# A change to a kernel

A Trainium2 kernel in raw Bass. Each change is traced through the code before it is run; then its result is given, and at the end why.

## The inputs

From the reference program:

~~~python
D_MODEL = 2048
BATCH = 1
SEQ = 256
DEPTH = 1
MIX_WIDTH = D_MODEL
POOL_WIDTH = MIX_WIDTH // 2
RWKV_WIDTH = MIX_WIDTH - POOL_WIDTH
POOL_WINDOWS = (2, 4, 8, 16)
N_POOL_GROUPS = len(POOL_WINDOWS)
POOL_GROUP = POOL_WIDTH // N_POOL_GROUPS
HEAD_SIZE = 64
N_RWKV_HEADS = RWKV_WIDTH // HEAD_SIZE
D_DECAY_LORA = 64
D_AAA_LORA = 64
D_MV_LORA = 32
D_GATE_LORA = 160
D_FF = 4 * D_MODEL
D_PLE = 256
NORM_EPS = 1e-6
GN_EPS = 64e-5
SHIFT_WIDTH = 3 * RWKV_WIDTH + D_DECAY_LORA + D_AAA_LORA + D_GATE_LORA
IN_WIDTH = POOL_WIDTH + SHIFT_WIDTH
GLA_HEADS = 4
GLA_DK = D_MODEL // 16
GLA_DV = D_MODEL // 8
GLA_GATE_RANK = 16
GLA_GATE_TAU = 16.0
GLA_CHUNK = 64
CONV_WIDTH = 4
NSA_HEADS = 8
NSA_KV_HEADS = 2
NSA_GROUP = NSA_HEADS // NSA_KV_HEADS
NSA_HEAD_DIM = 128
CMP_BLOCK = 32
CMP_STRIDE = 16
CMP_HIDDEN = 128
SEL_BLOCK = 64
SEL_TOPK = 16
WINDOW = 512
Q_BLOCK = 128
D_FF_2 = -(-8 * D_MODEL // (3 * 256)) * 256
EPS = 1e-6
NEG = -1e30
GLA_QK = GLA_HEADS * GLA_DK
def setup_inputs(seed=0):
    out = dict(first_inputs(seed))
    for name, value in second_inputs(seed + 1).items():
        if name != "x":
            out[name + "_2"] = value
    return out
def setup_inputs(seed=0):
    import zlib
    import numpy as np
    out = dict(_drawn_inputs(seed))
    spreads = {}
    factors = {'attn_norm': 3.089,
     'k_k': 6.054,
     'gn_g': 6.863,
     'gn_b': 6.575,
     'mlp_norm': 2.685,
     'ple_norm': 174.383,
     'attn_norm_g_2': 4.241,
     'gla_gate_w2_2': 3.24,
     'gla_gate_b_2': 64.0,
     'gla_norm_g_2': 6.719,
     'nsa_q_norm_g_2': 8.0,
     'nsa_kc_norm_g_2': 200.0,
     'nsa_ks_norm_g_2': 26.646,
     'nsa_kw_norm_g_2': 23.585,
     'cmp_k_pos_2': 8.0,
     'cmp_v_pos_2': 22.983,
     'ffn_norm_g_2': 12.669}
    for name, (base, spread) in spreads.items():
        noise = np.random.default_rng([zlib.crc32(name.encode()), seed]).standard_normal(out[name].shape)
        drawn = base * np.exp(spread * noise) if base else spread * noise
        out[name] = __import__('jax').numpy.asarray(drawn.astype(out[name].dtype))
    for name, factor in factors.items():
        out[name] = (out[name] * factor).astype(out[name].dtype)
    return out
~~~

## The kernel

This version passes the check below. Parts that the changes do not touch are left out, as marked.

~~~python
from contextlib import ExitStack
import numpy as np
import concourse.bass as bass
from concourse import mybir
F32 = mybir.dt.float32
ALU = mybir.AluOpType
ACT = mybir.ActivationFunctionType
AX = mybir.AxisListType.X
P = 128
T = 256
TT = T // P
D = 2048
KT = D // P
# ... lines 14 to 59 left out
    parts, at = constants(), 0
# ... lines 61 to 76 left out
SIGNALS = """
    w_used const_loaded zeroed rows_loaded norm_turned waup_loaded gup_loaded y_ready x_loaded sum_step
    out_stored w_low x_low rms_placed side_turned z_copied x1_low in_low head_sums wa_ready kk_squared head_acts
# ... lines 80 to 87 left out
    w_high x0_loaded x1_loaded n1_dve n1_act x1_high in_high wag_shifted lc_ready sd_ready gn_var gn_root
# ... lines 89 to 93 left out
def build(nc, inp, consts, out):
    ctx = ExitStack()
    places = {}
    def sbuf(name, shape, *r32_places):
        t = ctx.enter_context(nc.sbuf_tensor(name, shape, F32))
        at = nc.sbuf_base - 4 * int(np.prod(shape[1:]))
        places[name] = [(c, n, nc.alloc_sbuf_tensor_at(f"{name}_r{c}", [P, n], mybir.dt.float32r, offset=at + 4 * c))
                        for c, n in r32_places]
        return t
    def r32(ap, early=False):
        end = ap.offset + sum((n - 1) * step for step, n in list(ap.ap)[1:])
        known = places[ap.tensor.name]
        if ap.tensor.name == "arena":
            known = known[-EARLY:] if early else known[:-EARLY]
        for c, n, t in known:
            if c <= ap.offset and end < c + n:
                return bass.AP(tensor=t, offset=ap.offset - c, ap=[[n, P]] + [list(d) for d in ap.ap][1:])
    def high_of(ap, early=False):
        return r32(ap, early).bitcast(F32)
    xs = sbuf("xs", [P, TT, D])
    actT = sbuf("actT", [P, KT, T], (0, KT * T))
    ring = sbuf("ring", [P, 2, KT * CW], *((2048 * j, 2048) for j in range(8)))
# ... lines 116 to 125 stand in the diff
    R32_AT += [(SWL_AT, 56 * KT)]
    R32_AT += [(at // 8 * 8, n + 8) for at, n in ((Z_AT, 2048), (GA_AT, 2048))]
    EARLY = 2
    arena = sbuf("arena", [P, NA], *R32_AT)
    PS = ctx.enter_context(nc.psum_tensor("PS", [P, 8, 512], F32))
    S = {n: ctx.enter_context(nc.semaphore(n)) for n in SIGNALS.split()}
    def con(name):
        at, n = CONST_AT[name]
        return cst[:, at:at + n]
    def col(name, i=0):
        return pcol[:, COL[name] + i:COL[name] + i + 1]
    def split(v, dims):
        if len(dims) == 2:
            return v.rearrange("p (a b) -> p a b", a=dims[0])
        if len(dims) == 3:
            return v.rearrange("p (a b c) -> p a b c", a=dims[0], b=dims[1])
        if len(dims) == 4:
            return v.rearrange("p (a b c d) -> p a b c d", a=dims[0], b=dims[1], c=dims[2])
        return v
    def area(at, *dims):
        n = int(np.prod(dims))
        assert at + n <= NA, (at, dims)
        return split(arena[:, at:at + n], dims)
# ... lines 149 to 160 left out
    def unit_at(s, j):
        return ring[:, s, 2048 * j:2048 * (j + 1)]
    def half_at(s, q):
        return ring[:, s, 1024 * q:1024 * (q + 1)]
    def slot(s):
        return ring[:, s, :].rearrange("p (k n) -> p k n", k=KT)
    LO, HI = slice(0, C), slice(C, P)
    HALF = [LO, HI]
    ss, ms, sq, rs = (small[:, 2 * i:2 * i + 2] for i in range(4))
    gnm, gnv, gns = (small[:, 8 + 16 * i:24 + 16 * i] for i in range(3))
# ... lines 171 to 182 left out
    wag = area(AR_AT, KT, 288)
# ... lines 184 to 191 left out
    XH1, XL1 = ([unit_at(0, 2 * i + h).rearrange("p (k t) -> p k t", k=8) for h in range(2)] for i in range(2))
# ... lines 193 to 200 left out
    omu = small[:, 8:32]
# ... lines 202 to 208 left out
    bonus = zr
    Ytok = area(16 * ZW, TT, RW)
    waup = xflat[:, 0:RW]
    PW = T + 16
    ZP = xflat[:, RW:RW + HM * PW].rearrange("p (m t) -> p m t", m=HM)
    PB = [xflat[:, RW + HM * PW + i * PW:RW + HM * PW + (i + 1) * PW] for i in range(2)]
    SD = [area(SD_AT, HM, C), ring[:, 1, 0:HM * C].rearrange("p (m i) -> p m i", m=HM)]
    DIF = VM
    GT = area(B + 2048, HM, T)
    XN1 = area(B, TT, D)
    gain1 = small[:, 64:80]
    RB1 = area(AR_AT + 5632, T)
    chunk_sums = small[:, 56:64].rearrange("p (t c) -> p t c", t=TT)
    gain4 = small[:, 64:80]
    scaled_sums = small[:, 80:88].rearrange("p (t c) -> p t c", t=TT)
    rs_fin, rs_n4, rs_sq, rs_gate, rs_n5, scaled_ss = (small[:, 88 + 2 * i:90 + 2 * i] for i in range(6))
    SQ_AT = 26000
    square_out = area(SQ_AT, CW)
    diagonal = area(SQ_AT, TT, P)
    RB = con("levels")[:, 0:T]
    frow = area(25088, P)[0:16]
# ... lines 230 to 236 stand in the diff
    RQ = [area(8240 + 1024 * b, 4, T) for b in range(2)]
    pproj = area(8240, 4, 2, CW)
    ptok = area(AR_AT + 8192, TT, 256)
    pT = area(AR_AT + 8192, 2, T)
    fing = area(8240, 4, CW)
    TOK = {"n2": (HTH, HTL), "n3": (HTH, HTL), "n4": (XH, actT), "n5": (XH, HTL)}
    GC = 16 * (T + 3)
    ZG = area(0, 16, T + 3)
    LB = area(0, GH, T)
    WD = [area(1024 + 1024 * i, GH, T) for i in range(2)]
    Q1 = area(3072, GH, T)
    VTOK = area(0, TT, RW)
    KTOK = area(2048, TT, GH, GDK)
    GOQ = area(HTL_AT, 16, T)
    CV = area(GC + 4096, 16, T)
    OT = area(GC + 4096, TT, RW)
    XC = [area(10288 + 992 * i, CB, 31) for i in range(2)]
    actf = actT[:, :, :].rearrange("p k t -> p (k t)")
    gate_sb = split(actf[:, 3072:4096], (TT, CW))
    LRG, gates = area(16432, T), area(16688, TT, 24)
    LR = LRG[0:16]
    MX, SM, WT = (area(16736 + 48 * i, TT, 3, NH) for i in range(3))
    QSQ, KSQ = area(HTL_AT, 8, T), area(GC + 4096, 4, T)
# ... lines 260 to 263 left out
    SWH, SW = area(24064, KT, SWM), area(SWL_AT, KT, SWM)
# ... lines 265 to 269 left out
    GDEC = small[:, 8:8 + GH * NCH].rearrange("p (h c) -> p h c", h=GH)
# ... lines 271 to 280 left out
    PSW = [area(HIW_AT, 2, NH, P), area(XH_AT, 2, NH, T)]
# ... lines 282 to 285 left out
    HIO = [area(at, 1024) for at in (18944, 19968, HTL_AT, HTL_AT + 1024)]
# ... lines 287 to 291 left out
    def wcols(name, c0, n=CW, k0=0, nk=KT):
        return W[name].rearrange("(k p) n -> p k n", p=P)[:, k0:k0 + nk, c0:c0 + n]
    N_WAG, N_KRV, N_POOL, N_SMALL, N_OUT, N_F1, N_GATE = 0, 1, 7, 9, 10, 14, 46
    N_GLA, N_KCVC, N_KSVS, N_KWVW, N_GOQ, N_CMP, N_OUT2, N_REST2, N_F2, N_END = 50, 54, 55, 56, 57, 61, 62, 64, 66, 104
    F1_PARTS = 4
    F2_PARTS, F2_GROUPS = 3, 3
    F2_LAST = FF2 // CW - F2_PARTS * F2_GROUPS
    F2_N = 2 * F2_GROUPS + 4
    UNITS = {4: (0, 1, 2, 3), 3: (0, 1, 2), 2: (0, 2)}
    def used(n, i=None, per=2, unit=4):
        v = 4 * n + unit
        return v if i is None else i * (4 * per) + v
    def split_count(n, j, i=None, per=2):
# ... lines 305 to 307 left out
        return v if i is None else i * (4 * per) + v
# ... lines 309 to 311 left out
    def counts(units, j):
        q = units.index(j)
        return (units[q + 1] if q + 1 < len(units) else 4) - j
# ... lines 315 to 322 left out
    def _(sp):
        def load(n, dsts, srcs, i=None, per=2):
            for h in range(2):
                if n >= 2:
                    whole = n - 2 in (N_POOL, N_POOL + 1, N_SMALL)
                    sp.wait_ge(S["w_used"], used(n - 2, i, per, 4 if whole else 2 * (h + 1)))
                sp.dma_start(dsts[h], srcs[h]).then_inc(S[f"w_loaded{2 * (n % 2) + h}"], 16)
        def k_halves(n, name, c0, nc=CW, k0=0, nk=KT // 2, i=None, per=2, step=0, k_step=0):
# ... lines 331 to 340 left out
            load(n, dsts, srcs, i, per)
        def column_halves(n, name, c0, i=None, per=2, step=0):
            w = W[name].rearrange("(k p) n -> p k n", p=P)
            dsts, srcs = [], []
            for h in range(2):
                at = c0 + h * CW // 2
                dsts.append(ring[:, n % 2, 4096 * h:4096 * (h + 1)].rearrange("p (k n) -> p k n", k=KT))
                srcs.append(w[:, :, slice(at, at + CW // 2) if i is None else slice(i * step + at, i * step + at + CW // 2)])
            load(n, dsts, srcs, i, per)
# ... lines 350 to 360 left out
        for t, rows in enumerate(ROWS):
            at = 0
            for name, n in rows:
# ... lines 364 to 366 left out
                elif name == "mu_tail":
                    dst, src = prow[at:at + 1, t, 0:32], W["mu_shift"][26 * P:].unsqueeze(0)
                elif name == "r_k":
                    src = W["r_k"].rearrange("(r e) c -> r (e c)", e=2)
                elif name == "gla_conv_w_2":
# ... lines 372 to 376 left out
        def unit_load(n, j):
            if n > N_KRV:
                sp.wait_ge(S["w_used"], used(n - 1, unit=j + 1))
# ... lines 380 to 385 left out
            sp.dma_start(unit_at(1, j).rearrange("p (k n) -> p k n", k=8 if n < N_POOL else KT), src)\
# ... lines 387 to 389 left out
        sp.wait_ge(S["norm_turned"], KT // 2)
# ... lines 391 to 396 left out
        sp.wait_ge(S["w_used"], used(N_POOL + 1, unit=2))
        sp.dma_start(gup, W["g_up"][0:P]).then_inc(S["gup_loaded"], 16)
        sp.dma_start(gup2, W["g_up"][P:]).then_inc(S["gup_loaded"], 16)
        sp.wait_ge(S["w_used"], used(N_POOL + 1, unit=3))
# ... lines 401 to 403 left out
        sp.wait_ge(S["w_used"], used(N_SMALL))
        sp.dma_start(xs[:], xin).then_inc(S["x_loaded"], 16)
        for n in range(N_OUT + 1, N_F1):
            k_halves(n, "w_out", CW * (n - N_OUT))
        for i in range(F1_PARTS):
            for c in range(4):
                column_halves(N_F1 + c, "w_ffn_up", CW * c, i, 8, 4 * CW)
            for g in range(4):
                k_halves(N_F1 + 4 + g, "w_ffn_down", CW * g, i=i, per=8, k_step=KT)
        load_loop(N_GATE, 4, "w_ple_gate", 0)
        for i in range(2):
            for j in range(2):
                column_halves(N_GLA + j, "w_in_2", j * CW, i, step=2 * CW)
# ... lines 417 to 422 left out
        for n in range(N_OUT2, N_F2):
# ... lines 424 to 426 left out
        def ffn2_part(n, c0, groups, i=None):
            for m in range(groups):
                for j, name in enumerate(("w_gate_2", "w_up_2")):
                    column_halves(n + 2 * m + j, name, c0 + m * CW, i, F2_N, F2_GROUPS * CW)
            for g in range(4):
                k_halves(n + 2 * groups + g, "w_down_2", CW * g, k0=c0 // P, nk=(8, 4) if groups == 3 else 4,
                         i=i, per=F2_N, k_step=4 * F2_GROUPS)
        for i in range(F2_PARTS):
            ffn2_part(N_F2, 0, F2_GROUPS, i)
        ffn2_part(N_F2 + F2_PARTS * F2_N, F2_PARTS * F2_GROUPS * CW, F2_LAST)
# ... lines 437 to 441 left out
    def _(pe):
        def loaded(n, i=None):
            v = 16 * (n // 2 + 4)
            for h in range(2):
                pe.wait_ge(S[f"w_loaded{2 * (n % 2) + h}"], v if i is None else i * 16 + v)
        def rows_out(n, dst, m, k_tiles=KT, f0=0):
            for k in range(k_tiles):
                mm = pe.matmul(dst, slot(n % 2)[:, k, f0:f0 + m], actT[:, k, :], start=(k == 0), stop=(k == k_tiles - 1))
            return mm
        def chunk_rows(n, g, tiles=4):
            for f in range(tiles):
                mm = rows_out(n, half(g)[:, f, :], P, f0=f * P)
            return mm
        def three(dst, weights, tokens, first, last, early=False):
            (wh, wl), (xh, xl) = weights, tokens
            for q, (w, x) in enumerate(((wh, xh), (wh, xl), (wl, xh))):
                mm = pe.matmul(dst, r32(w, early), r32(x, early), start=first and q == 0, stop=last and q == 2)
            return mm
        def split_rows(n, g, tokens, i=None, per=2, fresh=None):
            xh, xl = tokens
            for j in range(4):
                pe.wait_ge(S["w_low"], split_count(n, j, i, per))
# ... lines 464 to 470 stand in the diff
                            pe.wait_ge(S["x_low"], XSPLIT[fresh] + 5 + k // 2)
                        c = slice(f * P, (f + 1) * P)
                        mm = three(pair[g][:, f, h * T:(h + 1) * T], (wh[:, k, c], wl[:, k, c]),
                                   (xh[:, k0 + k, :], xl[:, k0 + k, :]), k0 + k == 0, k0 + k == KT - 1)
                    if f:
                        mm.then_inc(S["w_used"], 1)
                    if fresh and j == 0 and f == (fresh == "n4"):
                        turn(fresh, 3)
        def turn(p, c):
            pe.wait_ge(S["sum_step"], CLOSES[p] + c + 1)
            banks = 2 if p == "n4" else 4
            for j in (2 * c, 2 * c + 1):
                if j >= banks:
                    pe.wait_ge(S["x_low"], XSPLIT[p] + j - banks + 1)
                for q in range(2):
                    for t in range(TT):
                        k = 2 * j + q
                        mm = pe.transpose(PS[:, 8 - banks + j % banks, q * T + t * P:q * T + (t + 1) * P],
                                          xs[:, t, k * P:(k + 1) * P], ident)
                mm.then_inc(S["norm_turned"], 1)
        def split_tokens(n, out, xh, xl, i=None, per=2, units=UNITS[4], ready=None, after=None):
            for q, j in enumerate(units):
# ... lines 493 to 499 stand in the diff
                        mm = three(out[:, t, :], (xh(x)[:, tok], xl(x)[:, tok]), (wh[:, k, :], wl[:, k, :]),
                                   x == 0, x == 4 * len(units) - 1)
                mm.then_inc(S["w_used"], counts(units, j))
                if after and q in after:
                    after[q]()
        def first_tokens():
            pe.wait_ge(S["const_loaded"], 32)
            pe.transpose(PS[:, 7, 0:16], arow, ident[0:16, 0:16]).then_inc(S["side_turned"], 1)
            for j in range(KT // 2):
                pe.wait_ge(S["x0_loaded" if j < 4 else "x1_loaded"], 16)
                if j == 7:
                    pe.wait_ge(S["n1_dve"], 1)
                for q in range(2):
                    for t in range(TT):
                        k = 2 * j + q
                        mm = pe.transpose(PS[:, j, q * T + t * P:q * T + (t + 1) * P], xs[:, t, k * P:(k + 1) * P], ident)
                mm.then_inc(S["norm_turned"], 1)
        def factors_over_rows(n):
            pe.wait_ge(S["rms_placed"], TT * (n + 1))
            for t in range(TT):
                mm = pe.matmul(PS[:, 4, t * P:(t + 1) * P], con("ones"), diagonal[:, t, :], start=True, stop=True)
# ... lines 521 to 523 left out
        def narrow(f, n):
            for k in range(KT):
# ... lines 526 to 530 left out
                mm = pe.matmul(half(0)[0:n, f, :], wag[:, k, f * P:f * P + n], actT[:, k, :], start=(k == 0), stop=(k == KT - 1))
# ... lines 532 to 540 left out
        def split_kr(n):
            pe.wait_ge(S["z_copied"], n)
            for j in range(4):
# ... lines 544 to 548 left out
                wh, wl = (a.rearrange("p (k n) -> p k n", k=8) for a in (high_at(u), unit_at(1, j)))
                for f in range(2):
                    for k in range(8):
                        c = slice(f * P, (f + 1) * P)
                        mm = three(pair[n % 2][:, f, h * T:(h + 1) * T], (wh[:, k, c], wl[:, k, c]),
                                   (XH1[j % 2][:, k, :], XL1[j % 2][:, k, :]), k0 + k == 0, k0 + k == KT - 1, True)
# ... lines 555 to 598 left out
        def pool_tile(q, half):
            u = 24 + q
            if half == 0:
# ... lines 602 to 604 left out
                elif q != 5:
                    pe.wait_ge(S["z_copied"], 7 + q if q < 5 else 8 + q)
            wh, wl = (a.rearrange("p (k n) -> p k n", k=KT) for a in (high_at(u), unit_at(1, q % 4)))
            for k in range(8 * half, 8 * half + 8):
                mm = three(PS[:, pool_bank(q), 0:T], (wh[:, k, :], wl[:, k, :]),
                           (XH1[half][:, k - 8 * half, :], XL1[half][:, k - 8 * half, :]), k == 0, k == KT - 1, True)
# ... lines 611 to 748 left out
        for i in range(F1_PARTS):
            if i == F1_PARTS - 1:
# ... lines 751 to 755 left out
            for c in range(4):
# ... lines 757 to 760 left out
                split_rows(N_F1 + c, c % 2, TOK["n2"], i, 8, fresh="n2" if i == c == 0 else None)
            for g in range(4):
# ... lines 763 to 766 left out
                if i == F1_PARTS - 1 and g == 1:
                    pe.wait_ge(S["side_copied"], 1)
                    pe.wait_ge(S["rs_ready"], 1)
                split_tokens(N_F1 + 4 + g, pair[g % 2], lambda k: XH[:, k, :], lambda k: actT[:, k, :], i, 8,
                             ready=(lambda q: pe.wait_ge(S["ffn1_low"], i * 4 + (q + 1))) if g == 0 else None,
                             after={0: lambda: turn("n3", g - 1)} if i == F1_PARTS - 1 and g else None)
# ... lines 773 to 782 left out
        for c in range(4):
            pe.wait_ge(S["sum_step"], SUM["gate"] + c - 1)
            split_tokens(N_GATE + c, pair[c % 2], lambda k: gh[:, k, :], lambda k: gl[:, k, :],
# ... lines 786 to 788 left out
        for c in range(4):
# ... lines 790 to 792 left out
            split_rows(N_GLA + c, c % 2, TOK["n4"], fresh="n4" if c == 0 else None)
            if c == 0:
                factors_over_rows(1)
        def half_unit(n, q):
            g, j, e = n % 2, q // 2, q % 2
            pe.wait_ge(S["w_low"], half_count(n, q))
            h, k0 = j // 2, j % 2 * 8 + 4 * e
            wh, wl = (a.rearrange("p (k n) -> p k n", k=4) for a in (HIH[q % 4], half_at(n % 2, q)))
            for f in range(2):
                c = slice(f * P, (f + 1) * P)
                for k in range(4):
                    dst, x = pair[g][:, f, h * T:(h + 1) * T], (XH[:, k0 + k, :], actT[:, k0 + k, :])
                    first, last = k0 + k == 0, k0 + k == KT - 1
                    if n in (N_KSVS, N_KWVW) and h == 1:
                        mm = three(dst, (x[0][:, c], x[1][:, c]), (wh[:, k, :], wl[:, k, :]), first, last)
                    else:
                        mm = three(dst, (wh[:, k, c], wl[:, k, c]), x, first, last)
            mm.then_inc(S["w_used" if e else "half_used"], 1)
        for n in range(N_KCVC, N_GOQ):
# ... lines 812 to 814 left out
            if n == N_KSVS:
                pe.wait_ge(S["w_low"], NARROW)
                for k in range(KT):
                    mm = three(PS[0:SWM, 4, 0:T], (SWH[:, k, :], SW[:, k, :]), (XH[:, k, :], actT[:, k, :]),
                               k == 0, k == KT - 1)
# ... lines 820 to 844 left out
        def gate_query(c, *units, between=None):
            n = N_GOQ + c
            for j in units:
# ... lines 848 to 964 left out
        def first_half(*qs):
            for q in qs:
# ... lines 967 to 969 left out
                pe.wait_ge(S["w_low"], half_count(n, q % 8))
# ... lines 971 to 974 left out
                wh, wl = (a.rearrange("p (k n) -> p k n", k=2) for a in (HIO[q % 4], half_at(n % 2, q % 8)))
                for k in range(2):
                    for t in range(TT):
                        x, tok = 2 * (q % 4) + k, slice(t * P, (t + 1) * P)
                        mm = three(first_sums[c][:, t, :], (XH2[:, x, tok], actT[:, x, tok]), (wh[:, k, :], wl[:, k, :]),
# ... lines 980 to 1020 left out
            for q, (s, kt) in enumerate(parts):
                g = g0 + q
                pe.wait_ge(S["pt_copied"], g + 1)
                if s == 2:
                    mm = pe.matmul(o, VCMP[:, kv, :], PTC[g % 4], start=False, stop=True)
                else:
                    mm = pe.matmul(o, VSW[:, s, kt, kv * DH:(kv + 1) * DH], PTR[g % 4], start=(q == 0), stop=False)
                mm.then_inc(S["pt_used"], 1)
                if q + 4 < len(parts):
                    turned(q + 4)
        pe.wait_ge(S["cs_read"], 2)
        pe.wait_ge(S["sum_step"], SUM["first2"] + 2)
        attention(0, 0, 8)
        attention(0, 1, 9)
        first_half(10, 11)
        attention(1, 0, 12)
        attention(1, 1, 13)
        first_half(14, 15)
        pe.wait_ge(S["att_out"], TT * KVH)
        for c in range(4):
            n = N_REST2 + c // 2
            if c >= 2:
# ... lines 1043 to 1049 stand in the diff
                        mm = three(pair[c % 2][:, t, :], (XH2[:, x, tok], actT[:, x, tok]), (wh[:, k, :], wl[:, k, :]),
                                   x == 8, x == KT - 1)
                mm.then_inc(S["w_used"], 1)
                if j % 2 == 0 and c:
                    turn("n5", c - 1)
        def ffn2_part(n, groups, silus, sums, i=None, per=F2_N):
            def at(v, step):
                return v if i is None else i * step + v
            units = UNITS[groups]
            for m in range(groups):
                if m == 0:
                    pe.wait_ge(S["sum_step"], at(sums - 1, 4))
                else:
                    pe.wait_ge(S["ffn2_scaled"], at(silus + m, F2_GROUPS))
                split_rows(n + 2 * m, 0, TOK["n5"], i, per, fresh="n5" if i == m == 0 else None)
                if i == m == 0:
                    factors_over_rows(2)
                if m == 0:
                    pe.wait_ge(S["sum_step"], at(sums, 4))
                else:
                    pe.wait_ge(S["ffn2_mul"], at(silus + m, F2_GROUPS))
                split_rows(n + 2 * m + 1, 1, TOK["n5"], i, per)
            for g in range(4):
# ... lines 1073 to 1076 left out
                split_tokens(n + 2 * groups + g, pair[g % 2], lambda k: HTH[:, k, :], lambda k: actT[:, k, :], i, per, units,
                             (lambda q: pe.wait_ge(S["ffn2_low"], at(silus + q + 1, F2_GROUPS))) if g == 0 else None)
        for i in range(F2_PARTS):
            ffn2_part(N_F2, F2_GROUPS, 0, SUM["ffn2"], i)
        ffn2_part(N_F2 + F2_PARTS * F2_N, F2_LAST, F2_PARTS * F2_GROUPS, SUM["ffn2"] + 4 * F2_PARTS)
    @block.scalar
    def _(act):
# ... lines 1084 to 1088 left out
        def copy(dst, src, scale=1.0):
            return act.activation(dst, src, ACT.Copy, scale=scale)
# ... lines 1091 to 1099 left out
        def scaled_squares(c):
            act.wait_ge(S["chunk_scaled"], c + 1)
            for t in range(TT):
                act.wait_ge(S["chunk_summed"], SUMMED["scaled"] - 8 + 2 * c + t)
                act.activation(square_out, xs[:, t, CW * c:CW * (c + 1)], ACT.Square,
                               accum_out=scaled_sums[:, t, c:c + 1]).then_inc(S["chunk_summed"], 1)
        def tokens_high(p, gain, c):
            banks = 2 if p == "n4" else 4
            for j in (2 * c, 2 * c + 1):
                act.wait_ge(S["norm_turned"], KT // 2 * NORMS[p] + j + 1)
                for q in range(2):
                    k = 2 * j + q
                    by = gain4[:, k:k + 1] if p == "n4" else col(gain, k)
                    ins = copy(r32(TOK[p][0][:, k, :]), PS[:, 8 - banks + j % banks, q * T:(q + 1) * T], by)
                ins.then_inc(S["x_high"], 1)
        def norm_chunk(p, gain, c):
            squares(p, c)
            tokens_high(p, gain, c)
        def high(n, js, i=None, per=2, units=UNITS[4], free=False):
            for j in js:
                if j % 2 == 0:
# ... lines 1121 to 1128 stand in the diff
        for j in range(1, KT // 2, 2):
            act.wait_ge(S["norm_turned"], j + 1)
            for q in range(2):
                k = 2 * j + q
                ins = copy(actT[:, k, :], PS[:, j, q * T:(q + 1) * T], gain1[:, k:k + 1])
            ins.then_inc(S["n1_act"], 1)
        act.activation(XN1[:, 0, :], xs[:, 0, :], ACT.Square, accum_out=ss[:, 0:1]).then_inc(S["chunk_summed"], 1)
        root("n1")
        for h in range(2):
            act.wait_ge(S["n1_dve"], 6 + h)
            copy(r32(XH1[h]), XN1[:, h, :].rearrange("p (k t) -> p k t", k=8)).then_inc(S["x1_high"], 1)
        def high1(n, *js):
            for j in js:
                u = 4 * (n - N_KRV) + j
                act.wait_ge(S[f"w_loaded{j}"], 16 * n)
                if high_free(u):
                    act.wait_ge(S["w_used"], high_free(u))
                copy(r32(high_at(u), True), unit_at(1, j)).then_inc(S["in_high"], 1)
        high1(1, 0, 1)
        act.wait_ge(S["side_turned"], 2)
        copy(pcol[:], PS[:, 5, 0:2 * P]).then_inc(S["z_copied"], 1)
        act.wait_ge(S["wag_shifted"], 1)
# ... lines 1151 to 1157 left out
        def z_out(n):
            act.wait_ge(S["w_used"], used(n))
            at = (8, 12, 0, 4, 16, 20)[n - N_KRV]
            for i in range(4):
                z, mu = pair[n % 2][:, i % 2, i // 2 * T:(i // 2 + 1) * T], col("mu_shift", at + i)
                copy(Z[:, at + i, 1:ZW], z, omu[:, at + i:at + i + 1])
                ins = copy((VM if at < 16 else tmp1)[:, (at + i) % 8, :], z, mu)
# ... lines 1165 to 1176 left out
        for m in range(HM):
            copy(kk[:, m, :], zk[:, m, :], col("k_k", m))
# ... lines 1179 to 1202 left out
        copy(kk.rearrange("p m t -> p (m t)"), banks4).then_inc(S["head_acts"], 1)
        high1(6, 3)
        high1(7, 0)
        for g in range(2 * (NCH - 1)):
            c, m0 = g // 2, g % 2 * 4
            act.wait_ge(S["bk_turned"], g + 1)
            copy(BKtok(c)[:, m0:m0 + 4, :], PS[:, 4 + g % 4, :].rearrange("p (m j) -> p m j", m=4)).then_inc(S["bk_copied"], 1)
        def pool_in(q):
            act.wait_ge(S["w_used"], used(N_POOL + q // 4, unit=q % 4 + 1))
            copy(ZP[:, q, 16:PW], PS[:, pool_bank(q), 0:T]).then_inc(S["z_copied"], 1)
# ... lines 1213 to 1217 left out
        for g in range(4):
            act.wait_ge(S["d_turned"], g + 1)
            copy(Di[:, 2 * g:2 * g + 2].rearrange("p m c j -> p (m c j)"), PS[:, INV[g], :]).then_inc(S["d_ready"], 1)
        def place_v(c):
            act.wait_ge(S["v_turned"], c + 1)
            for e in range(2):
                h = HALF[1 - e]
                ins = copy(UV(c)[h, :, e, :], PS[h, 4 + c, :].rearrange("p (m i) -> p m i", m=HM))
# ... lines 1226 to 1231 left out
        for e in range(2):
            copy(G[HALF[e], :, e, :, 0:C], AR[HALF[e], :, :, 0:C]).then_inc(S["at_placed"], 1)
# ... lines 1234 to 1240 left out
        def mixer_high(q):
            copy(r32(XH[:, 4 * q:4 * q + 4, :]), actT[:, 4 * q:4 * q + 4, :]).then_inc(S["mixed_high"], 1)
        def pool_scaled(h):
            act.wait_ge(S["w_used"], used(N_SMALL, unit=1 + 3 * h))
            for m in range(4 * h, 4 * h + 4):
                copy(actT[:, m, :], PS[:, m // 2, m % 2 * T:(m % 2 + 1) * T], col("pool_scale", m)).then_inc(S["pool_out"], 1)
            act.wait_ge(S["pool_out"], 4 * h + 4)
            mixer_high(h)
        def gate_out(h):
            act.wait_ge(S["w_used"], used(N_SMALL, unit=2 + h))
            copy(GT[:, 4 * h:4 * h + 4, :].rearrange("p m t -> p (m t)"), banks4[:, 1024 * h:1024 * (h + 1)])\
                .then_inc(S["gate_copied"], 1)
        for c in range(NCH):
            act.wait_ge(S["u_ready"], c + 1)
            copy(UV(c)[LO, :, 0, :], PS[LO, 1, :].rearrange("p (m i) -> p m i", m=HM)).then_inc(S["u_placed0"], 1)
            if c < 3:
                pool_in(5 + c)
            if c < NCH - 1:
                act.wait_ge(S["sd_ready"], c + 1)
                copy(UV(c + 1)[LO, :, 0, :], SD[(c + 1) % 2][LO]).then_inc(S["s_placed0"], 1)
# ... lines 1261 to 1264 left out
            elif c == 2:
                group_root(0)
            if c % 2:
                t = c // 2
                act.wait_ge(S["y_ready"], c + 1)
                copy(Ytok[:, t, :].rearrange("p (m e i) -> p e m i", m=HM, e=2),
# ... lines 1271 to 1287 left out
        for i in range(F1_PARTS):
            for c in range(8):
                n = N_F1 + c
# ... lines 1291 to 1294 left out
                if i == F1_PARTS - 1:
                    if c == 0:
                        act.wait_ge(S["side_turned"], 3)
                        copy(pT.rearrange("p k t -> p (k t)"), PS[:, 4, :]).then_inc(S["side_copied"], 1)
# ... lines 1299 to 1301 left out
                if c < 4:
                    act.wait_ge(S["w_used"], used(n, i, 8))
                    act.activation(by_half(RQ[c % 2]), out_rows(c % 2), ACT.Relu).then_inc(S["ffn1_relu"], 1)
        for c in range(4):
            n = N_GATE + c
# ... lines 1307 to 1313 left out
            act.wait_ge(S["w_used"], used(n))
# ... lines 1315 to 1319 left out
        def high_half(n, *qs):
            for q in qs:
                if q % 4 == 0:
                    act.wait_ge(S[f"w_loaded{2 * (n % 2) + q // 4}"], 16 * (n // 2 + 4))
                if n == N_KCVC and q < 4:
                    act.wait_ge(S["w_used"], used(n - 1, unit=q // 2 + 1))
                elif q % 2:
# ... lines 1327 to 1329 left out
                copy(r32(HIH[q % 4]), half_at(n % 2, q)).then_inc(S["w_high"], 1)
        for c in range(4):
            n = N_GLA + c
# ... lines 1333 to 1343 left out
        def values_out(n):
            act.wait_ge(S["groups_read"], 10 + n - N_KSVS)
            for t in range(TT):
                ins = copy(VSW[:, n - N_KSVS, t], pair[n % 2][:, t, T:2 * T], rs_n4[:, t:t + 1])
# ... lines 1348 to 1356 left out
        act.wait_ge(S["w_used"], used(N_GLA + 3))
        copy(r32(SWH), SW).then_inc(S["w_high"], 1)
# ... lines 1359 to 1399 left out
        def v_copy(t):
            act.wait_ge(S["gv_turned"], t + 1)
            copy(VTOK[:, t, :], PS[:, 4 + 2 * t:6 + 2 * t, :].rearrange("p b n -> p (b n)")).then_inc(S["gkv_copied"], 1)
        def o_copy(t):
            act.wait_ge(S["go_ready"], 2 * t + 2)
            copy(OT[:, t, :], PS[:, 4:6, :].rearrange("p b n -> p (b n)")).then_inc(S["o_copied"], 1)
        act.wait_ge(S["gk_turned"], 1)
        copy(KTOK.rearrange("p t h d -> p (t h d)"), PS[:, 6:8, :].rearrange("p b n -> p (b n)")).then_inc(S["gkv_copied"], 1)
# ... lines 1408 to 1412 left out
        for i in range(2):
            copy(XC[i][:, :, 30:31], PS[:, 2, i * CB:(i + 1) * CB].unsqueeze(2)).then_inc(S["side_copied"], 1)
        act.wait_ge(S["nk_ready"], 2)
        o_copy(0)
        def o_root(t):
            act.wait_ge(S["gn_var"], TT + t + 1)
            act.activation(small[:, 32:36], small[:, 28:32], ACT.Sqrt).then_inc(S["gn_root"], 1)
        def high_first(*qs):
            for q in qs:
# ... lines 1422 to 1424 left out
                if q < 2:
                    act.wait_ge(S["w_used"], used(N_GOQ + 3))
                elif q < 4:
                    act.wait_ge(S["on_read"], 4)
                elif q % 2:
# ... lines 1430 to 1432 left out
                copy(r32(HIO[q % 4]), half_at(n % 2, q % 8)).then_inc(S["w_high"], 1)
# ... lines 1434 to 1440 left out
        def attention_high(t, kv):
            k = 8 + kv * GRP
            copy(r32(XH2[:, k:k + GRP, t * P:(t + 1) * P]), PS[:, kv, :].rearrange("p (h t) -> p h t", h=GRP))\
# ... lines 1444 to 1450 left out
        for i in range(4):
            act.wait_ge(S["on_read"], i + 1)
            copy(r32(XH2[:, 2 * i:2 * i + 2, :]), actT[:, 2 * i:2 * i + 2, :]).then_inc(S["gla_high"], 1)
        act.wait_ge(S["w_used"], used(N_CMP))
        for i in range(2):
            link(copy(HB[i][:, 0:1], PS[:, 3, i * 31 + 30:i * 31 + 31]))
# ... lines 1457 to 1462 left out
        copy(VCMP.rearrange("p v d -> p (v d)"), PS[0:NB, 3, P:P + KVH * DH]).then_inc(S["side_copied"], 1)
# ... lines 1464 to 1480 left out
        for kv in range(KVH):
            for s, kt in [(s, kt) for s in range(2) for kt in range(TT)] + [(2, 0)]:
                act.wait_ge(S["pt_ready"], g + 1)
                act.wait_ge(S["pt_used"], g - 3)
                if s == 2:
                    ins = copy(PTC[g % 4], PS[0:NB, PT_BANKS[g % 4], :])
                else:
                    ins = copy(PTR[g % 4], PS[:, PT_BANKS[g % 4], :])
# ... lines 1489 to 1495 left out
        act.wait_ge(S["w_used"], used(N_OUT2 + 1, unit=3))
        high(N_REST2, (1, 2, 3), free=True)
        for c in range(4):
# ... lines 1499 to 1502 left out
            elif c == 2:
                high(N_F2, (0, 1))
        high(N_F2, (2,))
        def ffn2_part(n0, groups, i=None, last=False):
            plan = [UNITS[4]] * (2 * groups) + [UNITS[groups]] * 4 + [UNITS[4]]
            for c, (units, after) in enumerate(zip(plan, plan[1:])):
                n = n0 + c
                high(n, units[-1:], i, F2_N, units)
# ... lines 1511 to 1513 left out
                if not (last and c == len(plan) - 2):
                    high(n + 1, after[:-1], i, F2_N, after)
# ... lines 1516 to 1518 left out
        for i in range(F2_PARTS):
            ffn2_part(N_F2, F2_GROUPS, i)
        ffn2_part(N_F2 + F2_PARTS * F2_N, F2_LAST, last=True)
    @block.vector
    def _(v):
# ... lines 1524 to 1537 left out
            for t in range(TT):
                v.tensor_scalar(diagonal[:, t, :], ident, factors[:, t:t + 1], None, ALU.mult).then_inc(S["rms_placed"], 1)
        def copy_rows(n, rows=RB):
            v.wait_ge(S["rb_turned"], n)
            link(v.tensor_copy(rows, PS[:, 4, 0:T]))
        def times_rows(dst, src, rows=RB):
            by = rows[0:dst.shape[0]]
            for n in reversed(dst.shape[1:-1]):
                by = by.unsqueeze(1).broadcast_to([by.shape[0], n] + list(by.shape[1:]))
            return v.tensor_tensor(dst, src, by, ALU.mult)
        def tokens_low(p, gain, c):
            banks = 2 if p == "n4" else 4
            th, tl = TOK[p]
            for j in (2 * c, 2 * c + 1):
                v.wait_ge(S["x_high"], XSPLIT[p] + j + 1)
                for q in range(2):
                    k = 2 * j + q
                    by = gain4[:, k:k + 1] if p == "n4" else col(gain, k)
                    ins = v.scalar_tensor_tensor(r32(tl[:, k, :]), PS[:, 8 - banks + j % banks, q * T:(q + 1) * T], by,
                                                 high_of(th[:, k, :]), ALU.mult, ALU.subtract)
                ins.then_inc(S["x_low"], 1)
        def low(n, js, i=None, per=2, units=UNITS[4]):
# ... lines 1560 to 1566 stand in the diff
                ins = v.tensor_tensor(xs[:, :, at], pair[g], xs[:, :, at], ALU.add)
            else:
                for t in range(TT):
                    ins = v.scalar_tensor_tensor(xs[:, t, at], pair[g][:, t], by[:, t:t + 1], xs[:, t, at], ALU.mult, ALU.add)
            ins.then_inc(S["sum_step"], 1)
        def columns(c):
            return slice(CW * c, CW * (c + 1))
        v.wait_ge(S["side_turned"], 1)
        v.tensor_copy(gain1, PS[:, 7, 0:16]).then_inc(S["n1_dve"], 1)
        v.wait_ge(S["n1_dve"], 1)
        for j in range(0, KT // 2, 2):
            v.wait_ge(S["norm_turned"], j + 1)
            for q in range(2):
                k = 2 * j + q
                ins = v.tensor_scalar(actT[:, k, :], PS[:, j, q * T:(q + 1) * T], gain1[:, k:k + 1], None, ALU.mult)
            ins.then_inc(S["n1_dve"], 1)
        link(v.tensor_tensor_reduce(out=XN1[:, 1, :], in0=xs[:, 1, :], in1=xs[:, 1, :], scale=1.0, scalar=0.0,
                                    op0=ALU.mult, op1=ALU.add, accum_out=ss[:, 1:2]))
        v.wait_ge(S["chunk_summed"], SUMMED["n1"])
        link(root("n1", v.tensor_scalar(ms, ss, 1.0 / D, EPS, ALU.mult, ALU.add), rs))
        place_diagonal(rs)
        copy_rows(1, RB1)
# ... lines 1589 to 1592 left out
        def low1(n, *js):
            for j in js:
                u = 4 * (n - N_KRV) + j
                v.wait_ge(S["in_high"], u + 1)
                w = unit_at(1, j)
                v.tensor_tensor(r32(w), w, high_of(high_at(u), True), ALU.subtract).then_inc(S["in_low"], 1)
        for h in range(2):
            v.wait_ge(S["x1_high"], h + 1)
            v.tensor_tensor(r32(XL1[h]), XN1[:, h, :].rearrange("p (k t) -> p k t", k=8), high_of(XH1[h]), ALU.subtract)\
# ... lines 1602 to 1605 left out
        v.wait_ge(S["w_used"], used(N_WAG))
# ... lines 1607 to 1611 left out
        v.tensor_tensor(DIF[:, 0:2, :], Z[:, 24:26, 0:T], Z[:, 24:26, 1:ZW], ALU.subtract)
        link(v.tensor_tensor(DIF[0:32, 2, :], Z[0:32, 26, 0:T], Z[0:32, 26, 1:ZW], ALU.subtract))
# ... lines 1614 to 1654 left out
        for m in range(HM):
            ins = v.tensor_scalar(tmp1[:, m, :], ga[:, m, :], 1.0, col("k_a", m), ALU.subtract, ALU.mult)
# ... lines 1657 to 1706 left out
        for lv in range(len(LEVELS)):
# ... lines 1708 to 1719 left out
            elif lv in (1, 3):
# ... lines 1721 to 1725 left out
        def group_squares(t):
# ... lines 1727 to 1730 left out
            link(v.tensor_tensor(y, y, along(gnm, C), ALU.subtract))
# ... lines 1732 to 1740 left out
        for c in range(NCH):
# ... lines 1742 to 1747 left out
            elif c == 2:
# ... lines 1749 to 1763 left out
        def mixer_low(q):
            v.wait_ge(S["mixed_high"], q + 1)
            x = actT[:, 4 * q:4 * q + 4, :]
            v.tensor_tensor(r32(x), x, high_of(XH[:, 4 * q:4 * q + 4, :]), ALU.subtract).then_inc(S["sum_step"], 1)
# ... lines 1768 to 1784 left out
        for c in range(4):
# ... lines 1786 to 1789 left out
            add_out(used(N_OUT + c), c % 2, columns(c))
        for i in range(F1_PARTS):
            for c in range(8):
                n = N_F1 + c
# ... lines 1794 to 1798 left out
                if i == F1_PARTS - 1:
                    if c == 4:
                        v.wait_ge(S["side_turned"], 3)
                        g4 = COL["attn_norm_g_2"]
                        v.tensor_tensor(gain4, PS[:, 5, 0:16], pcol[:, g4:g4 + KT], ALU.mult).then_inc(S["rs_ready"], 1)
                    if c > 4:
                        tokens_low("n3", "ple_norm", c - 5)
                if 1 <= c <= 4:
                    v.wait_ge(S["ffn1_high"], i * 4 + c)
                    tiles = slice(4 * (c - 1), 4 * c)
                    v.tensor_tensor(r32(actT[:, tiles]), RQ[(c - 1) % 2], high_of(XH[:, tiles]), ALU.subtract).then_inc(S["ffn1_low"], 1)
                low(n + 1, (0, 1, 2), i, 8)
                if c >= 4:
                    add_out(used(n, i, 8), c % 2, columns(c - 4), rs_sq)
        def scale_residual(c):
            v.wait_ge(S["fing_loaded"], 16)
            v.wait_ge(S["norm_turned"], KT // 2 * NORMS["n4"] + 2 * c + 2)
# ... lines 1816 to 1818 left out
        for c in range(4):
            n, r = N_GATE + c, xs[:, :, columns(c)]
# ... lines 1821 to 1831 left out
        def low_half(n, *qs):
            for q in qs:
                v.wait_ge(S["w_high"], half_count(n, q))
                u = half_at(n % 2, q)
                v.tensor_tensor(r32(u), u, high_of(HIH[q % 4]), ALU.subtract).then_inc(S["w_low"], 1)
# ... lines 1837 to 1847 left out
        def group_out(c):
            n = N_GLA + c
            v.wait_ge(S["w_used"], used(n))
# ... lines 1851 to 1853 left out
        for c in range(4):
            n = N_GLA + c
# ... lines 1856 to 1872 left out
            elif c < 3:
# ... lines 1874 to 1880 left out
        def keys_out(n):
            v.wait_ge(S["w_used"], used(n))
# ... lines 1883 to 1890 left out
        def level_diffs(*levels):
            for n in levels:
# ... lines 1893 to 1895 left out
                v.tensor_tensor(halves(WD[n % 2], w, 0), ref, first, ALU.subtract)
                v.tensor_tensor(halves(WD[n % 2], w, 1), halves(LB, w, 1), ref, ALU.subtract).then_inc(S["level_diff"], 1)
# ... lines 1898 to 1915 left out
        def gate_query(c):
            v.wait_ge(S["w_used"], used(N_GOQ + c))
# ... lines 1918 to 1934 left out
        v.wait_ge(S["w_high"], NARROW)
        v.tensor_tensor(r32(SW), SW, high_of(SWH), ALU.subtract).then_inc(S["w_low"], 1)
# ... lines 1937 to 1953 left out
        link(v.scalar_tensor_tensor(LB, LB, 0.0, Q1, ALU.min, ALU.subtract))
# ... lines 1955 to 1958 left out
        v.tensor_tensor(K4.rearrange("p h (c j) -> p (h c) j", c=NCH), along(lbf[:, :, C - 1], C), lbf, ALU.subtract)\
# ... lines 1960 to 2019 left out
        om, ov, osq = small[:, 24:28], small[:, 28:32], small[:, 32:36]
        oj = area(XH_AT + 2048, GH, GDV)
        def low_first(*qs):
            for q in qs:
                n = N_OUT2 + q // 8
                v.wait_ge(S["w_high"], half_count(n, q % 8))
                u = half_at(n % 2, q % 8)
                v.tensor_tensor(r32(u), u, high_of(HIO[q % 4]), ALU.subtract).then_inc(S["w_low"], 1)
# ... lines 2028 to 2080 left out
        def attention_low(t, kv):
            v.wait_ge(S["att_high"], t * KVH + kv + 1)
            k = 8 + kv * GRP
            v.tensor_tensor(r32(actT[:, k:k + GRP, t * P:(t + 1) * P]), PS[:, kv, :].rearrange("p (h t) -> p h t", h=GRP),
                            high_of(XH2[:, k:k + GRP, t * P:(t + 1) * P]), ALU.subtract).then_inc(S["att_out"], 1)
# ... lines 2086 to 2096 left out
        def mixed_low(i):
            v.wait_ge(S["gla_high"], i + 1)
            x = slice(2 * i, 2 * i + 2)
            v.tensor_tensor(r32(actT[:, x, :]), actT[:, x, :], high_of(XH2[:, x, :]), ALU.subtract).then_inc(S["gla_low"], 1)
# ... lines 2101 to 2159 left out
        for c in range(4):
# ... lines 2161 to 2164 left out
            elif c == 2:
                low(N_F2, (0, 1))
            add_out(4 * N_REST2 + 2 * c + 2, c % 2, columns(c))
        low(N_F2, (2,))
        def ffn2_part(n0, groups, muls, i=None, last=False):
# ... lines 2170 to 2172 left out
            for c, (units, after) in enumerate(zip(plan, plan[1:])):
                n = n0 + c
                low(n, units[-1:], i, F2_N, units)
# ... lines 2176 to 2179 left out
                if c % 2 == 0 and 2 <= c <= 2 * groups:
# ... lines 2181 to 2183 left out
                    v.tensor_tensor(r32(actT[:, tiles]), RQ[1], high_of(HTH[:, tiles]), ALU.subtract).then_inc(S["ffn2_low"], 1)
                if not (last and c == len(plan) - 2):
                    low(n + 1, after[:-1], i, F2_N, after)
                if c < 2 * groups and c % 2 == 0:
                    if i == c == 0:
                        copy_rows(3)
                    v.wait_ge(S["w_used"], used(n, i, F2_N))
                    times_rows(by_half(RQ[0]), out_rows(0)).then_inc(S["ffn2_scaled"], 1)
                elif c < 2 * groups:
                    v.wait_ge(S["w_used"], used(n, i, F2_N))
                    v.wait_ge(S["ffn2_silu"], at(muls + c // 2 + 1))
                    v.tensor_tensor(by_half(RQ[1]), out_rows(1), by_half(RQ[0]), ALU.mult).then_inc(S["ffn2_mul"], 1)
                elif c >= 2 * groups:
                    g = c - 2 * groups
                    add_out(used(n, i, F2_N), g % 2, columns(g), rs_n5)
        for i in range(F2_PARTS):
            ffn2_part(N_F2, F2_GROUPS, 0, i)
        ffn2_part(N_F2 + F2_PARTS * F2_N, F2_LAST, F2_PARTS * F2_GROUPS, last=True)
    @block.gpsimd
    def _(pool):
# ... lines 2204 to 2211 left out
        pool.wait_ge(S["w_used"], used(N_KRV + 3))
# ... lines 2213 to 2223 left out
        for m in range(HM):
# ... lines 2225 to 2233 left out
            link(pool.tensor_tensor(ZP[:, m, 16:PW], src[:, 16:PW], ZP[:, m, 16:PW], ALU.subtract))
# ... lines 2235 to 2238 left out
        for i in range(F1_PARTS):
            for c in range(4):
                pool.wait_ge(S["ffn1_relu"], i * 4 + (c + 1))
                r = RQ[c % 2]
                pool.tensor_tensor(r32(XH[:, 4 * c:4 * c + 4]), r, r, ALU.mult)
                pool.tensor_tensor(r, r, r, ALU.mult).then_inc(S["ffn1_high"], 1)
        pool.wait_ge(S["ffn1_low"], 4 * F1_PARTS)
# ... lines 2246 to 2253 left out
        pool.wait_ge(S["w_used"], used(N_GLA - 1))
# ... lines 2255 to 2278 left out
        for i in range(F2_PARTS):
            for m in range(F2_GROUPS):
                pool.wait_ge(S["ffn2_mul"], i * F2_GROUPS + (m + 1))
                pool.tensor_tensor(r32(HTH[:, 4 * m:4 * m + 4]), RQ[1], one, ALU.mult).then_inc(S["ffn2_high"], 1)
        for m in range(F2_LAST):
            pool.wait_ge(S["ffn2_mul"], F2_PARTS * F2_GROUPS + m + 1)
            pool.tensor_tensor(r32(HTH[:, 4 * m:4 * m + 4]), RQ[1], one, ALU.mult).then_inc(S["ffn2_high"], 1)
# ... lines 2286 to 2307 left out
~~~

## The check

Each version is built for the chip and then run in the instruction-level simulator with its race detector on. The run must end, and the outputs must be finite and agree with the reference within bounds. A version can fail by a data race, a semaphore race, a deadlock, NaN or inf, wrong values, a read of memory that it has not written, or a refusal by the build. The simulator fills memory that was never written with NaN and refuses most reads of bytes that still belong to an earlier tile.

## Change 1, to the kernel above

~~~diff
--- before.py
+++ after.py
@@ -116,10 +116,11 @@
     GLAMASK_AT = CONST_AT["glamask"][0]
     cst = sbuf("cst", [P, GLAMASK_AT])
     pcol = sbuf("pcol", [P, 2 * P])
-    small = sbuf("small", [P, 104])
+    small = sbuf("small", [P, 132])
     NA = 26560
     HIW_AT, XH_AT, HTH_AT, HTL_AT = 16896, 12336, 0, 4144
-    R32_AT = [(HIW_AT + 2048 * j, 2048) for j in range(4)] + [(at, KT * T) for at in (XH_AT, HTH_AT, HTL_AT)]
+    WIDE_AT = 16448
+    R32_AT = [(HIW_AT + 2048 * j, 2048) for j in range(4)] + [(WIDE_AT + 2112 * j, 2112) for j in range(4)] + [(at, KT * T) for at in (XH_AT, HTH_AT, HTL_AT)]
     Z_AT = 16 * (T + 1)
     GA_AT, A_AT = 27 * (T + 1) + 3 * 2048, 27 * (T + 1) + 5 * 2048
     SWL_AT = 25088
@@ -230,7 +231,16 @@
     arow = frow
     gup, gup2 = ring[:, 1, 2048:3072], ring[0:32, 1, 3072:4096]
     poolw = ring[:, 1, 4096:6144].rearrange("p (q n) -> p q n", q=8)
-    HIW = [area(HIW_AT + 2048 * j, 2048) for j in range(4)]
+    def high_home(n, i, j):
+        if n < 0:
+            part = (i or 0) + (n - N_F1) // 8
+        elif n >= N_F2:
+            part = (i or 0) + (n - N_F2) // F2_N
+        elif n<0:
+            part = 0
+        else:
+            return area(HIW_AT + 2048 * j, 2048)
+        return area(WIDE_AT + 2112 * j + 16 * part, 2048)
     HIH = [area(HIW_AT + 1024 * j, 1024) for j in range(4)]
     XH = area(XH_AT, KT, T)
     HTH, HTL = area(HTH_AT, KT, T), area(HTL_AT, KT, T)
@@ -464,7 +474,7 @@
                 h, k0 = j // 2, j % 2 * 8
                 if fresh and j < 2:
                     pe.wait_ge(S["x_low"], XSPLIT[fresh] + 4 + 2 * j)
-                wh, wl = (a.rearrange("p (k n) -> p k n", k=8) for a in (HIW[j], unit_at(n % 2, j)))
+                wh, wl = (a.rearrange("p (k n) -> p k n", k=8) for a in (high_home(n, i, j), unit_at(n % 2, j)))
                 for f in range(2):
                     for k in range(8):
                         if fresh and j == 1 and f == 0 and k in (4, 6):
@@ -493,7 +503,7 @@
                 pe.wait_ge(S["w_low"], split_count(n, j, i, per))
                 if ready is not None:
                     ready(q)
-                wh, wl = (a.rearrange("p (k n) -> p k n", k=4) for a in (HIW[j], unit_at(n % 2, j)))
+                wh, wl = (a.rearrange("p (k n) -> p k n", k=4) for a in (high_home(n, i, j), unit_at(n % 2, j)))
                 for k in range(4):
                     for t in range(TT):
                         x, tok = 4 * q + k, slice(t * P, (t + 1) * P)
@@ -1043,7 +1053,7 @@
                 pe.wait_ge(S["sum_step"], SUM["out2"] + c - 1)
             for j in (2 * (c % 2), 2 * (c % 2) + 1):
                 pe.wait_ge(S["w_low"], split_count(n, j))
-                wh, wl = (a.rearrange("p (k n) -> p k n", k=4) for a in (HIW[j], unit_at(n % 2, j)))
+                wh, wl = (a.rearrange("p (k n) -> p k n", k=4) for a in (high_home(n, i, j), unit_at(n % 2, j)))
                 for k in range(4):
                     for t in range(TT):
                         x, tok = 8 + j % 2 * 4 + k, slice(t * P, (t + 1) * P)
@@ -1121,8 +1131,8 @@
                     v = 16 * (n // 2 + 4)
                     act.wait_ge(S[f"w_loaded{2 * (n % 2) + j // 2}"], v if i is None else i * (8 * per) + v)
                 if not free:
-                    act.wait_ge(S["w_used"], used(n - 1, i, per, j + 1))
-                copy(r32(HIW[j]), unit_at(n % 2, j)).then_inc(S["w_high"], counts(units, j))
+                    act.wait_ge(S["w_used"], used(n - 1, i, per, 4 if n == N_F2 else j + 1))
+                copy(r32(high_home(n, i, j)), unit_at(n % 2, j)).then_inc(S["w_high"], counts(units, j))
         act.dma_start(cst[:, 0:2 * P], consts[:, 0:2 * P]).then_inc(S["const_loaded"], 16)
         act.dma_start(arow, W["attn_norm"].rearrange("(r c) -> r c", c=P)).then_inc(S["const_loaded"], 16)
         act.wait_ge(S["n1_dve"], 1)
@@ -1560,7 +1570,7 @@
             for j in js:
                 v.wait_ge(S["w_high"], split_count(n, j, i, per) + (counts(units, j) - 1))
                 u = unit_at(n % 2, j)
-                v.tensor_tensor(r32(u), u, high_of(HIW[j]), ALU.subtract).then_inc(S["w_low"], counts(units, j))
+                v.tensor_tensor(r32(u), u, high_of(high_home(n, i, j)), ALU.subtract).then_inc(S["w_low"], counts(units, j))
         def add_out(w, g, at, by=None):
             v.wait_ge(S["w_used"], w)
             if by is None:
~~~

### Trace

1. Hunks in order.
- Allocations: `small` grows from 104 to 132 columns. `WIDE_AT = 16448` is new, and four float32r windows of 2112 columns go into `R32_AT` between the four `HIW_AT` windows and the XH/HTH/HTL ones.
- `HIW` is replaced by `high_home(n, i, j)`. It returns the old 2048-column place for n below `N_F2`, otherwise `WIDE_AT + 2112*j + 16*part`.
- `split_rows`, `split_tokens` and the `N_REST2` loop on PE read the high weights through `high_home`.
- `high` on Activation writes through it, and its wait becomes `used(n - 1, i, per, 4 if n == N_F2 else j + 1)` on `w_used`.
- `low` on Vector reads through it.

2. Does `high_home` name one place for writer and readers? `F2_N = 2*3 + 4 = 10`. The ring unit is 2048 = KT*CW/4, so CW = 512. D_FF_2 is 5632, which gives 11 column groups and F2_LAST = 2.
- First trip: n = 66..75, i = 0, part 0.
- The prefetch `high(n + 1, ...)` at c = 9 uses n = 76, i = 0, so part 0 + 1 = 1. The next trip uses n = 66, i = 1, part 1, which is the same place.
- Last prefetch: i = 2, n = 76, part 3. The closing part starts at n = 96 with i None: (96-66)//10 = 3.
The early `high(N_F2, (0, 1))` has i None, part 0, and matches i = 0. The names agree throughout.

3. Do bounds and the `r32` lookup hold? The highest end is 16448 + 6336 + 48 + 2048 = 24880, below NA = 26560 and below SWL_AT = 25088. Inside a window, 48 + 2048 = 2096 is under 2112. For j = 1 the span 18560..20608 starts inside the HIW window 16896..18944 but ends past it, so that entry is rejected and the wide one is taken. j = 0 starts at 16448, before any HIW window. j = 2 (20672..22720) and j = 3 (22784..24832) each straddle an HIW boundary too. HIH pieces of 1024 still match HIW first. `known[:-EARLY]` drops only the last two entries, which are appended later. The lookup is sound.

4. In the `N_REST2` loop, `high_home(n, i, j)` uses an `i` that is not a parameter there. `for i in range(F1_PARTS)` in the same PE function has bound it, and for n = 64, 65 the `else` branch returns before `i` is used. The `n < 0` branches are never taken. Harmless.

5. What do the wide windows now overlap? WIDE slot 1 (18560..20608) covers the end of HIW[0] and most of HIW[1]. A write for `N_F2`, j = 0 at 16448..18496 touches only HIW[0], but j = 1 touches HIW[0] and HIW[1], and j = 2 and 3 likewise touch two each. A per-unit wait would no longer be exact, and the new unit 4 makes the copy follow all of n = 65. It also newly covers 16448..16896, where `LRG`, `gates`, MX, SM and WT stand. Those belong to gating and attention, and PE has `att_out` waited before n = 64. The remaining readers are in left-out lines.

6. Question: can the stronger wait be met where it stands? `used(65, unit=4)` = 4*65 + 4 = 264. Before, j = 0 and 1 waited for 261 and 262. PE increments per j in the rest loop: c = 0 gives 257, 258; c = 1 gives 259, 260; c = 2 (j = 0, 1) gives 261, 262; c = 3 (j = 2, 3) gives 263, 264. So 264 needs PE to finish c = 3, j = 3.

7. PE order in c = 3: j = 2 multiplies, then `mm.then_inc(S["w_used"], 1)` brings 263. Then `if j % 2 == 0 and c: turn("n5", c - 1)` is met, which is `turn("n5", 2)`. Its first line is `pe.wait_ge(S["sum_step"], CLOSES[p] + c + 1)`, that is CLOSES["n5"] + 3. It then transposes `xs[:, t, k * P:...]` for j = 4, 5, so k = 8..11, columns 1024..1535. That is residual chunk 2, which `add_out` for c = 2 finishes. The CLOSES table is left out, but the count of c + 1 and these columns fit three residual adds: chunks 0, 1 and 2. Only after this does j = 3 bring 264.

8. Who makes the third `sum_step`? On Vector, in `for c in range(4)`:
`elif c == 2: low(N_F2, (0, 1))`
`add_out(4 * N_REST2 + 2 * c + 2, c % 2, columns(c))`.
For c = 2, `low` comes first in program order. It executes `v.wait_ge(S["w_high"], split_count(n, j, i, per) + ...)` for n = 66, j = 0. The body of `split_count` is left out, but `low` subtracts the high copy of unit 66/0, so it waits for the increment of that copy. The Vector queue takes its stream in order, so `add_out(262, ...)` for chunk 2 stands behind it.

9. Who makes that `w_high`? Activation at c == 2: `high(N_F2, (0, 1))`. `free` is False, so it waits `w_used` >= 264 before `copy(r32(high_home(66, None, 0)), ...)`.
The loop is therefore:
- Activation waits for 264, which PE gives after `turn("n5", 2)`.
- PE waits in `turn("n5", 2)` for the third add.
- Vector's third add is behind `low(N_F2, 0)`, which waits for Activation's copy.
With the old waits, 261 and 262 came from c = 2, before that turn, and the circle was open.

10. Is there another source for any of these semaphores? `w_used` at this point is incremented by PE's multiplies only; `w_high` comes from the Activation copies here, as the gpsimd part raises `ffn2_high` instead; `sum_step` in this loop comes from `add_out`. PE's c = 3 entry wait, SUM["out2"] + 2, is met by chunks 0 and 1, so PE does arrive at the turn. The stall depends on no timing.

11. Remaining places. `small` grows by 28 columns, 112 bytes per partition, with nothing printed using them. Within F2, a part shift of 16 columns moves only inside the slot of the same j, guarded by the per-unit wait. Later units with n > 66 keep `j + 1`. For the n = 76 prefetch, the wait is `used(75, i, 10, j + 1)`, which is also the same slot.

12. Weighing: the placement and lookup hold. The wait raised to unit 4 closes a circle over Activation, PE and Vector that every schedule meets in the last output-projection chunk. The forecast is a hang, with Activation held at `w_used` 264 while PE has given 263. The doubt left is the unseen `CLOSES` entry and the left-out lines of both loops.

Verdict before the run: it deadlocks (chance of passing: 4 in 100).

### Result

The version deadlocked.

~~~text
DeadlockException: Deadlock detected!
simulate(): machine quiescent with 30 timeline(s) still parked — deadlock:
  core 0 I-12839: parked on SemWait { wait: SyncWait { sync_type: semaphore, id: 109, ant_name: Some("sum_step"), wait_mode: sem_ge_imm, wait_value: Some(35), wait_reg: None }, receive_overhead_ns: 12 }
  core 0 I-19697: parked on SemWait { wait: SyncWait { sync_type: semaphore, id: 100, ant_name: Some("w_used"), wait_mode: sem_ge_imm, wait_value: Some(264), wait_reg: None }, receive_overhead_ns: 8 }
  core 0 I-21749: parked on SemWait { wait: SyncWait { sync_type: semaphore, id: 208, ant_name: Some("w_high"), wait_mode: sem_ge_imm, wait_value: Some(258), wait_reg: None }, receive_overhead_ns: 7 }
[cut]
~~~

## Why change 1 failed

Another version passed the same check. Against the failing version:

~~~diff
--- before.py
+++ after.py
@@ -120,7 +120,7 @@
     NA = 26560
     HIW_AT, XH_AT, HTH_AT, HTL_AT = 16896, 12336, 0, 4144
     WIDE_AT = 16448
-    R32_AT = [(HIW_AT + 2048 * j, 2048) for j in range(4)] + [(WIDE_AT + 2112 * j, 2112) for j in range(4)] + [(at, KT * T) for at in (XH_AT, HTH_AT, HTL_AT)]
+    R32_AT = [(WIDE_AT, 8640)] + [(at, KT * T) for at in (XH_AT, HTH_AT, HTL_AT)]
     Z_AT = 16 * (T + 1)
     GA_AT, A_AT = 27 * (T + 1) + 3 * 2048, 27 * (T + 1) + 5 * 2048
     SWL_AT = 25088
@@ -232,11 +232,11 @@
     gup, gup2 = ring[:, 1, 2048:3072], ring[0:32, 1, 3072:4096]
     poolw = ring[:, 1, 4096:6144].rearrange("p (q n) -> p q n", q=8)
     def high_home(n, i, j):
-        if n < 0:
-            part = (i or 0) + (n - N_F1) // 8
+        if N_F1 <= n < N_GATE:
+            part = ((i or 0) + (n - N_F1) // 8) % F1_PARTS
         elif n >= N_F2:
             part = (i or 0) + (n - N_F2) // F2_N
-        elif n<0:
+        elif N_GATE <= n < N_GLA:
             part = 0
         else:
             return area(HIW_AT + 2048 * j, 2048)
@@ -1131,7 +1131,7 @@
                     v = 16 * (n // 2 + 4)
                     act.wait_ge(S[f"w_loaded{2 * (n % 2) + j // 2}"], v if i is None else i * (8 * per) + v)
                 if not free:
-                    act.wait_ge(S["w_used"], used(n - 1, i, per, 4 if n == N_F2 else j + 1))
+                    act.wait_ge(S["w_used"], used(n - 1, i, per, min(j + 2, 4) if n == N_GLA else j + 1))
                 copy(r32(high_home(n, i, j)), unit_at(n % 2, j)).then_inc(S["w_high"], counts(units, j))
         act.dma_start(cst[:, 0:2 * P], consts[:, 0:2 * P]).then_inc(S["const_loaded"], 16)
         act.dma_start(arow, W["attn_norm"].rearrange("(r c) -> r c", c=P)).then_inc(S["const_loaded"], 16)
~~~

The new wait in `high`, `used(n - 1, i, per, 4 if n == N_F2 else j + 1)`, asks 4*65 + 4 = 264 before the first high copy of `N_F2` (66), at Activation's `elif c == 2: high(N_F2, (0, 1))`. PE gives 261 and 262 in c = 2 and 263 at c = 3, j = 2. Before j = 3 can give 264 it runs `turn("n5", 2)`, which opens with `pe.wait_ge(S["sum_step"], CLOSES[p] + c + 1)`, the printed 35. On Vector the third residual `add_out` stands behind `low(N_F2, (0, 1))`, which waits for the high copy, the printed `w_high` 258. Each of the three parked waits so needs the next. Ids I-12839, I-19697 and I-21749 are likely PE, Activation and Vector in that order; the message names no engine.

The rule is in the code: a wait may not ask for an increment that its own result must precede. The third repair hunk drops the `N_F2` case, so j = 0 and 1 ask 261 and 262 again. That cures the circle. It stays safe for the overlap: wide place j touches only `HIW` places j - 1 and j, whose readers end by unit j + 1.

On a chip the same waits could not be met; the debugging page lists unsatisfiable semaphore waits as a cause of hangs. Not run.

The trace in hindsight. Steps 6 to 9 decided it: 264 against 263, the turn before j = 3, and the add queued behind `low`. The part of the message shown before its cut prints those three waits.

Step 5 is false in "A per-unit wait would no longer be exact": j = 1 (18560..20608) touches the first and second old places, and its wait for unit 2 covers both readers; j = 2 (20672..22720) and j = 3 (22784..24832) likewise reach back only one place.

The unprinted `CLOSES["n5"]` is settled: 35 - 3 gives 32. Step 8 rested on the left-out body of `split_count`; the parked 258 fits it. The left-out readers of 16448..16896 in step 5 are settled only by the passing run, which uses the same place.

To carry over. When a semaphore wait is raised to cover a wider overlap, list which engine gives the last counted increment and what it waits for first, and work out from the byte ranges how many units the overlap really needs.
